# A change to a kernel

A Trainium2 kernel in raw Bass. Each change is traced through the code before it is run; then its result is given, and at the end why.

## The inputs

From the reference program:

~~~python
D_MODEL = 1024
BATCH = 1
SEQ = 2048
DEPTH = 1
DEC_BATCH = 8
DEC_SEQ = 4
PAST_LEN = 2048
PAGE_SIZE = 128
HEAD_DIM = 64
ATT_WIDTH = D_MODEL // 2
ATT_HEADS = ATT_WIDTH // HEAD_DIM
SSM_WIDTH = D_MODEL - ATT_WIDTH
SSM_CH = 16
SSM_GROUPS = SSM_WIDTH // SSM_CH
SSM_STATE = 64
DILATIONS = ((128, 1), (512, 4), (2048, 16))
MAX_SPAN = max(w for w, _ in DILATIONS)
Q_BLOCK = 128
FFN_HIDDEN = -(-8 * D_MODEL // (3 * 256)) * 256
N_MOD = 6
EPS = 1e-6
kernel_name = 'hymba_s5_longnet_decode_step'
~~~

The reference program's inputs, by name, type and shape:

~~~text
x_prompt: float32 [1, 2048, 1024]
x_sample: float32 [8, 4, 1024]
cache_k: float32 [1, 8, 2048, 8, 64]
cache_v: float32 [1, 8, 2048, 8, 64]
state_ssm_re: float32 [1, 8, 32, 64]
state_ssm_im: float32 [1, 8, 32, 64]
c_prompt: float32 [1, 1024]
c_sample: float32 [8, 1024]
norm1_g: float32 [1, 1024]
norm2_g: float32 [1, 1024]
w_ada: float32 [1, 1024, 6144]
b_ada: float32 [1, 6144]
w_in: float32 [1, 1024, 2048]
q_gain: float32 [1, 64]
k_gain: float32 [1, 64]
ssm_a_re: float32 [1, 32, 64]
ssm_a_im: float32 [1, 32, 64]
ssm_log_dt: float32 [1, 32]
ssm_b_re: float32 [1, 32, 64, 16]
ssm_b_im: float32 [1, 32, 64, 16]
ssm_c_re: float32 [1, 32, 16, 64]
ssm_c_im: float32 [1, 32, 16, 64]
ssm_d: float32 [1, 512]
w_glu: float32 [1, 512, 512]
attn_out_g: float32 [1, 512]
ssm_out_g: float32 [1, 512]
w_out: float32 [1, 1024, 1024]
w_gate: float32 [1, 1024, 2816]
w_up: float32 [1, 1024, 2816]
w_down: float32 [1, 2816, 1024]
~~~

## The kernel

This version passes the check below. Parts that the changes do not touch are left out, as marked.

~~~python
import concourse.bass as bass
from concourse import mybir
from contextlib import ExitStack
import math
F32 = mybir.dt.float32
F32R = mybir.dt.float32r
ALU = mybir.AluOpType
ACT = mybir.ActivationFunctionType
AX = mybir.AxisListType
D = 1024
SEQ = 2048
NB, TS = 8, 4
NS = NB * TS
ROWS = SEQ + NS
HEADS, HD = 8, 64
AW = HEADS * HD
SW = D - AW
GROUPS, CH, ST = 32, 16, 64
# ... lines 19 to 22 left out
KT = D // 128
class Steps:
    def __init__(self, eng, sem, base=0):
        self.eng, self.sem, self.base, self.n = eng, sem, base, 0
    def did(self, instruction):
        instruction.then_inc(self.sem, 1)
        self.n += 1
    def wait(self):
        self.eng.wait_ge(self.sem, self.base + self.n)
    def link(self, instruction):
        self.did(instruction)
        self.wait()
# ... lines 35 to 38 left out
    def sb(self, name, shape, dt=F32):
        return self.ctx.enter_context(self.nc.sbuf_tensor(name + self.suffix, shape, dt))
    def ps(self, name, shape):
        return self.ctx.enter_context(self.nc.psum_tensor(name + self.suffix, shape, F32))
    def sem(self, name):
        handle = self.ctx.enter_context(self.nc.semaphore(name + self.suffix))
        self.nums.append(handle.num)
        return handle
# ... lines 47 to 59 left out
    def sem2(self, name):
        return [self.sem(f"{name}{p}") for p in range(2)]
class Turn:
    def __init__(self, add, i=None, mult=0):
        self.add, self.i, self.mult = add, i, mult
    def __add__(self, k):
        return Turn(self.add + k, self.i, self.mult)
    def times(self, num, den=1):
        c = self.add // den * num
        return c if self.i is None else self.i * (self.mult // den * num) + c
    @property
    def idx(self):
        return self.times(1)
    def slot(self, n):
        return self.add % n
def run_steps(eng, step, sections, mult):
    for first, end, looped in sections:
        if looped:
            with eng.Fori(0, (end - first) // mult) as i:
                for j in range(mult):
                    step(Turn(first + j, i, mult))
        else:
            for n in range(first, end):
                step(Turn(n))
def lookahead(eng, ahead, behind, tiles, sections):
    ahead(Turn(0))
    def step(n):
        if n.i is not None or n.add + 1 < tiles:
            ahead(n + 1)
        behind(n)
    run_steps(eng, step, sections, 2)
def wait(eng, sem, value):
    if not isinstance(value, int) or value > 0:
        eng.wait_ge(sem, value)
# ... lines 94 to 109 left out
QB = 128
# ... lines 111 to 113 left out
def attention_stage(nc, t, const):
    BLOCKS = SEQ // QB
    STEPS = BLOCKS * len(DILATIONS)
    SCALE = HD ** -0.5
    SECTIONS = ((0, 4, False), (4, 16, True), (16, 20, False), (20, 32, True), (32, 36, False),
                (36, 44, True), (44, 48, False))
# ... lines 120 to 138 left out
        P = Pool_(nc, ctx)
        mask = P.sb("a_mask", [128, 2 * QB])
        gate = P.sb("a_gate", [1, 1])
# ... lines 142 to 146 left out
        pr = P.sb("a_probs", [128, 2, HEADS, 2 * QB])
# ... lines 148 to 176 left out
            def step(n):
                p, r = n.slot(2), n.slot(4)
                wait(sp, kT_ps, n.times(1) - 1)
                sp.dma_start(q[:, p].unsqueeze(1), rows(t["q"], n)).then_inc(qk_loaded[p], 16)
                sp.dma_start(k[:, p].unsqueeze(1), rows(t["k_prompt"], n)).then_inc(qk_loaded[p], 16)
                wait(sp, pv_done, n.times(4) - 8)
                sp.dma_start(v[:, r].unsqueeze(1), rows(t["v_prompt"], n)).then_inc(v_loaded[r], 16)
# ... lines 184 to 206 left out
            def step(n):
                first, last = n.i is None and n.add == 0, n.i is None and n.add == STEPS - 1
                if not first:
                    probs_out(n + -1, 1)
                if not last:
                    keys_out(n + 1)
                if not first:
                    probs_out(n + -1, 3)
                exps(n, 0)
                exps(n, 1)
# ... lines 217 to 266 left out
            def step(n):
                first, last = n.i is None and n.add == 0, n.i is None and n.add == STEPS - 1
                for quad in range(2):
                    if not last:
                        (queries, keys)[quad](n + 1)
                    if not first:
                        probs(n + -1, 2 * quad)
                        probs(n + -1, 2 * quad + 1)
                    scores(n, quad)
                    if not first:
                        values(n + -1, 2 * quad)
                        values(n + -1, 2 * quad + 1)
# ... lines 279 to 317 left out
            def step(n):
                first, last = n.i is None and n.add == 0, n.i is None and n.add == STEPS - 1
                if not last:
                    queries_out(n + 1)
                for quad in range(2):
                    if not first:
                        probs_out(n + -1, 2 * quad)
                    maxima(n, quad)
                if not first:
                    outputs_out(n + -1)
# ... lines 328 to 332 left out
LC = 8
GB = 8
BLKS = GROUPS // GB
NCH = SEQ // LC
HALF = NCH // 128
Z_W, Z_M, Z_C, Z_CJ, Z_T = 0, 2 * GB * 128, 3 * GB * 128, 4 * GB * 128, 5 * GB * 128
Z_COLS = Z_T + 2 * GB * NCH
# ... lines 340 to 342 left out
def bc(ap, shape):
    return ap.broadcast_to(shape)
def front_stage(nc, t, const, keep):
# ... lines 346 to 349 left out
    UG = 2
    UNITS = GROUPS // UG
    OCT = 8
# ... lines 353 to 361 left out
    with ExitStack() as ctx:
        P = Pool_(nc, ctx)
        with ExitStack() as under:
            w_raw = [[under.enter_context(nc.sbuf_tensor(f"p_raw{a}{k}", [128, W2], F32)) for k in range(KT)] for a in range(2)]
            hT_raw = under.enter_context(nc.sbuf_tensor("p_hT_raw", [128, 2, 2, D], F32))
# ... lines 367 to 387 left out
        bA, bJ, b1, b2, bbA, bbJ, cA, cJ = (P.sb("z_" + v, [128, OCT, CH]) for v in ("bA", "bJ", "b1", "b2", "bbA", "bbJ", "cA", "cJ"))
# ... lines 389 to 401 left out
        g0 = hT_raw[:, 1, 0]
        tab = ring[:, 0].rearrange("p (a g k) -> p a g k", a=2, g=UG)
        tt = ring[:, 1, 0:UG * NCH].rearrange("p (g k) -> p g k", g=UG)
        ident, eps, sgn, nsgn = (const[v] for v in ("ident", "eps", "sgn", "nsgn"))
        pw, rho8, z = keep["pw"], keep["rho8"], t["zc"]
# ... lines 407 to 410 left out
        (d_c, d_prm, d_ba, d_mst, d_g, d_x, d_qk, d_v, d_u, d_sA, d_sg, d_zc, d_zw, d_zm) = (
            P.sem("p_" + v) for v in ("dc", "dprm", "dba", "dmst", "dg", "dx", "dqk", "dv", "du", "dsA", "dsg",
                                      "dzc", "dzw", "dzm"))
# ... lines 414 to 421 left out
        (s_dve, s_pool, s_ep, s_w, s_cm, s_wt, s_wTo, s_mp, s_m, s_tab) = (P.sem("z_" + v) for v in (
            "dve", "pool", "ep", "w", "cm", "wt", "wTo", "mp", "m", "tab"))
# ... lines 424 to 708 left out
        def _(dve):
# ... lines 710 to 767 left out
            for i in range(7):
                er, ei = ep[:, i, 0, :], ep[:, i, 1, :]
                last = cmul(ep[:, i + 1, 0, :], ep[:, i + 1, 1, :], er, ei, er, ei, q)
# ... lines 771 to 798 left out
            def octet(o, ps):
                gs = slice(o * OCT, (o + 1) * OCT)
# ... lines 801 to 818 left out
                dve.tensor_scalar(cJ[:, :, :].rearrange("p g c -> p (g c)"), ps[:, 128:256], -1.0, None, ALU.mult).then_inc(s_small, 1)
                dve.wait_ge(s_small, o + 1)
            def unit(u):
                l = UG * (u % 4)
                gs, gg = slice(l, l + UG), slice(u * UG, (u + 1) * UG)
                pr, pi = (bc(pwR[:, a, gs, :].unsqueeze(3), [128, UG, LC, CH]) for a in range(2))
# ... lines 825 to 835 left out
                pr, pi = (bc(pw[:, a, gg, :].unsqueeze(3), [128, UG, LC + 1, CH]) for a in range(2))
# ... lines 837 to 839 left out
                dve.wait_ge(d_zc, 32 * u)
# ... lines 841 to 847 left out
            def toeplitz_out(u):
                j = UG * (u % 2)
                dve.wait_ge(s_mp, u + 1)
                if u >= 2 and u % 2 == 0:
                    dve.wait_ge(d_zm, 16 * LC * (u // 2))
                dve.tensor_copy(m_sb[:, j:j + UG, CH:], psY[0:CH, 0:UG * 128].rearrange("p (g x) -> p g x", x=128)[:, :, CH:])
                for g in range(UG):
                    last = dve.scalar_tensor_tensor(m_sb[:, j + g, 0:CH], ident[0:CH, 0:CH], dT[:, u * UG + g:u * UG + g + 1],
                                                    psY[0:CH, g * 128:g * 128 + CH], ALU.mult, ALU.add)
                last.then_inc(s_m, 1)
# ... lines 858 to 861 left out
            dve.scalar_tensor_tensor(A[:, :], out_ps[:, D:W2], 1.0, g0, ALU.add, ALU.mult).then_inc(scaled, 1)
# ... lines 863 to 872 left out
            for n in range(T):
# ... lines 874 to 890 left out
                dve.tensor_tensor(qk[0:r, :].rearrange("p (a d) -> p a d", d=HD),
                                  out_ps[0:r, 0:2 * AW].rearrange("p (a d) -> p a d", d=HD),
                                  hss[0:r, 2, :].unsqueeze(2).broadcast_to([r, 2 * HEADS, HD]), ALU.mult).then_inc(qk_normed, 1)
# ... lines 894 to 900 left out
        def _(pool):
            st = Steps(pool, s_pool)
            pool.dma_start(din[:, :], t["ssm_d"].rearrange("(g c) -> g c", c=CH)).then_inc(d_gain, 16)
# ... lines 904 to 908 left out
            st.did(pool.memset(zeros[:, :], 0.0))
            st.link(pool.memset(first[:, :], 0.0))
            for c in range(4):
                st.did(pool.memset(first[32 * c:32 * c + 1, :], 1.0))
            st.wait()
            def gained(n):
                r = rows(n)
                pool.wait_ge(qk_normed, n + 1)
                v = qk[0:r, :].rearrange("p (j a d) -> p j a d", j=2, d=HD)
                g = gqk[0:r, :].rearrange("p (j d) -> p j d", j=2).unsqueeze(2).broadcast_to([r, 2, HEADS, HD])
                pool.tensor_tensor(v, v, g, ALU.mult).then_inc(qk_gained, 1)
            def powers(half):
                gs = slice(16 * half, 16 * half + 16)
                if half:
                    pool.wait_ge(s_tab, UNITS // 2)
                for f in range(2):
                    st.did(pool.memset(ab[:, f, 0, :, 0:1], 1.0))
                    st.did(pool.memset(ab[:, f, 1, :, 0:1], 0.0))
                st.wait()
                for i in range(4):
                    m = 1 << i
                    for f in range(2):
                        er, ei = (bc(ep[:, 4 * f + i, a, gs].unsqueeze(2), [128, 16, m]) for a in range(2))
# ... lines 932 to 936 left out
                        last = pool.tensor_tensor(q1, s, er, ALU.mult)
                    st.link(last)
                    for f in range(2):
                        q0, q1 = (ring[:, 1, (2 * f + j) * 128:(2 * f + j) * 128 + 16 * m].rearrange("p (g m) -> p g m", m=m) for j in range(2))
                        pool.tensor_tensor(ab[:, f, 0, :, m:2 * m], ab[:, f, 0, :, m:2 * m], q0, ALU.subtract)
                        last = pool.tensor_tensor(ab[:, f, 1, :, m:2 * m], ab[:, f, 1, :, m:2 * m], q1, ALU.add)
                    st.link(last)
            def table(v):
                l = (UG * v) % 16
                low = [bc(ab[:, 0, a, l:l + UG, :].unsqueeze(2), [128, UG, 16, 16]) for a in range(2)]
                high = [bc(ab[:, 1, a, l:l + UG, :].unsqueeze(3), [128, UG, 16, 16]) for a in range(2)]
# ... lines 948 to 952 left out
                pool.tensor_tensor(o[0], o[0], q, ALU.subtract)
# ... lines 954 to 956 left out
                pool.wait_ge(s_tab, v + 1)
                zb, g = z[v // 4], (v % 4) * UG
                pool.dma_start(zb[:, Z_T:Z_COLS].rearrange("p (a g k) -> p a g k", a=2, g=GB)[:, :, g:g + UG, :], tab).then_inc(d_zt, 16)
            pool.wait_ge(d_gain, 48)
            done = 0
            for n in range(T):
                gained(n)
                if n == 0:
                    for b in range(BLKS):
                        pool.dma_start(z[b][:, Z_M:Z_C].rearrange("p (g x) -> p g x", x=128), bc(zeros[:, :].unsqueeze(1), [128, GB, 128])).then_inc(d_zero, 16)
                if n % 4 == 1 and n // 4 + 1 < GROUPS // OCT:
                    pool.wait_ge(s_small, n // 4 + 1)
                    load_octet(pool, n // 4 + 1)
                if n == POOL_FIRST - 1:
                    pool.wait_ge(s_pair, 2 * KT)
                    pool.wait_ge(s_ep, 1)
                    powers(0)
                if n >= POOL_FIRST:
                    upto = min(UNITS, UNITS * (n - POOL_FIRST + 1) // (T - 1 - POOL_FIRST))
                    while done < upto:
                        if done == UNITS // 2:
                            powers(1)
                        table(done)
# ... lines 980 to 1203 stand in the diff
def sample_buffers(nc, P):
    return {"kt": P.sb("b_k", [128, S_RING, S_TILES, AW]), "vt": P.sb("b_v", [128, S_RING, S_TILES, AW]),
            "kn": P.sb("b_kn", [S_NEW, S_RING, AW]), "vn": P.sb("b_vn", [S_NEW, S_RING, AW]),
            "d_k": [P.sem(f"b_dk{x}") for x in range(S_RING)], "d_v": [P.sem(f"b_dv{x}") for x in range(S_RING)]}
def load_sample(sp, t, buf, n, which):
    p = n % S_RING
    name, new, dst, dstn, sem = (("cache_k", "k_new", "kt", "kn", "d_k"), ("cache_v", "v_new", "vt", "vn", "d_v"))[which]
    dst, dstn, sem, seq = buf[dst], buf[dstn], buf[sem][p], t[name][n]
    sp.dma_start(dst[:, p, 0:TS, :], seq.rearrange("(n d) c -> n d c", d=16)[:, 0:TS, :]).then_inc(sem, 16)
    sp.dma_start(dst[:, p, TS:2 * TS, :], seq[PAST - 512:, :].rearrange("(n d) c -> n d c", d=4)).then_inc(sem, 16)
    sp.dma_start(dst[:, p, 2 * TS, :], seq[PAST - 128:, :]).then_inc(sem, 16)
    rows = bass.AP(t[new].tensor, n * TS * AW, [[0, 3], [AW, TS], [1, AW]])
    sp.dma_start(dstn[:, p, :], rows).then_inc(sem, 16)
def sample_attention_stage(nc, t, const):
    COLS = S_TILES * 128 + S_NEW
    BANKS = ((0, 512), (512, 1024), (1024, COLS))
    PAIRS = AW // 128
    GT = S_TILES + 1
    ROWS8 = 2 * TS
    BY_ACT, BY_DVE = (0, 1, 2, 3, 6, 8), (4, 5, 7, 9)
    SCALE = HD ** -0.5
    with ExitStack() as ctx:
        P = Pool_(nc, ctx)
        buf = const["sample"]
# ... lines 1228 to 1232 left out
        pr = P.sb("b_pr", [128, COLS])
# ... lines 1234 to 1237 left out
        gate = P.sb("b_gate", [1, 1])
        ps_t = [P.ps(f"b_ps_t{x}", [128, 512]) for x in range(3)]
        ps_s = [P.ps(f"b_ps_s{x}", [128, 512]) for x in range(3)]
        ps_p = P.ps("b_ps_p", [128, 512])
        ps_o = P.ps("b_ps_o", [128, 512])
        (d_q, d_mask, made, qTp, qz_made, kTp, kTa, kTd, scored, masked, s_top, shift, exped, pTp, pTs, pvp, rd, omd, d_o) = (P.sem("b_" + x) for x in (
# ... lines 1244 to 1247 left out
        def turned_out(eng, i):
            n, g = divmod(i, GT)
# ... lines 1250 to 1256 left out
        def keys_src(i):
            g = i % GT
            w = 128 if g < S_TILES else S_NEW
            return ps_t[i % 3][:, 0:PAIRS * w].rearrange("p (j k) -> p j k", j=PAIRS)
# ... lines 1261 to 1279 left out
        def _(pool):
# ... lines 1281 to 1285 left out
            last = mask[0:32, 2 * TS * 128:S_TILES * 128]
# ... lines 1287 to 1297 left out
        def _(pe):
            ident = const["ident"]
            rows8 = ident[:, :].rearrange("p (j i) -> p j i", i=32)[:, :, 0:ROWS8]
            def transposes(n):
                p = n % S_RING
                pe.wait_ge(d_k[p], 64 * (n // S_RING + 1))
                for g in range(GT):
                    i = n * GT + g
                    if i >= 3:
                        turned_out(pe, i - 3)
                    elif i == 0:
                        pe.wait_ge(qz_made, 1)
                    for j in range(PAIRS):
                        cols = slice(j * 128, (j + 1) * 128)
                        if g < S_TILES:
                            mm = pe.transpose(ps_t[i % 3][:, cols], kt[:, p, g, cols], ident[:, :])
                        else:
                            mm = pe.transpose(ps_t[i % 3][:, j * S_NEW:(j + 1) * S_NEW], kn[:, p, cols], ident[0:S_NEW, 0:S_NEW])
                    mm.then_inc(kTp, 1)
# ... lines 1317 to 1333 left out
            def values(n):
# ... lines 1335 to 1339 left out
                for g in range(GT):
                    k = 128 if g < S_TILES else S_NEW
                    for j in range(PAIRS):
                        cols = slice(j * 128, (j + 1) * 128)
# ... lines 1344 to 1361 left out
        def _(act):
            def keys_out(n, gs):
                for g in gs:
# ... lines 1365 to 1368 left out
                    act.activation(keys_dst(g), keys_src(i), ACT.Copy).then_inc(kTa, 1)
            keys_out(0, BY_ACT)
            for n in range(NB):
# ... lines 1372 to 1376 left out
                act.activation(pr[:, :], pr[:, :], ACT.Exp, scale=SCALE, bias=ntop[:, :], accum_out=den[:, :]).then_inc(exped, 1)
# ... lines 1378 to 1381 left out
                act.activation(outs[:, n, :], ps_o[:, 0:128], ACT.Copy, scale=rden[:, :]).then_inc(omd, 1)
        @block.vector
        def _(dve):
# ... lines 1385 to 1393 left out
            for e in range(2):
                half = slice(e * HD, (e + 1) * HD)
                last = dve.tensor_copy(qz[half, :, :, e:ROWS8:2].rearrange("p n j t -> p j n t"),
# ... lines 1397 to 1424 left out
def mix_stage(nc, t, const):
    TILES = SEQ // 128 + 1
    SECTIONS = ((0, 1, False), (1, TILES - 4, True), (TILES - 4, TILES, False))
    KS = SW // 128
    NP = len(DILATIONS)
    with ExitStack() as ctx:
        P = Pool_(nc, ctx)
# ... lines 1432 to 1434 left out
        g2 = P.sb("c_g2", [128, D])
# ... lines 1436 to 1461 left out
        d_w, d_g = P.sem("c_dw"), P.sem("c_dg")
        d_a, d_x, d_1, d_h = P.sem2("c_da"), P.sem2("c_dx"), P.sem2("c_d1"), const["h2_stored"]
# ... lines 1464 to 1473 left out
        def _(sp):
# ... lines 1475 to 1487 left out
            for k in range(KT):
                name, at = ("attn_out_g", k) if k < AW // 128 else ("ssm_out_g", k - AW // 128)
# ... lines 1490 to 1500 left out
            def step(n):
                p, r = n.slot(2), rows_of(n)
                if exists(n + 3):
                    sp.wait_ge(ymd, n.times(1) + 2)
                    sp.wait_ge(merged, n.times(1) + 2)
                    load_a(n + 3)
                sp.wait_ge(x1d, n.times(1) + 1)
                if exists(n + 2):
                    load_x(n + 2)
                sp.dma_start(t["x1"][tile_rows(n), :], x1[0:r, p]).then_inc(d_1[p], 16)
# ... lines 1511 to 1521 left out
            def step(n):
                r, j = rows_of(n), 1 if is_sample(n) else 0
                pool.wait_ge(s_dve, n.times(1) + 1)
                pool.tensor_tensor(h2[0:r, :], h2[0:r, :], B2[0:r, j], ALU.add).then_inc(h2d, 1)
                if n.i is not None or n.add > 0:
                    store_h(n + -1)
# ... lines 1528 to 1573 left out
            def step(n):
                last = n.i is None and n.add == TILES - 1
                if not last:
                    gates(n + 1)
                project(n)
                if n.i is not None or n.add > 0:
                    normed_T(n + -1)
                if not last:
                    merged_T(n + 1)
# ... lines 1583 to 1623 left out
            def step(n):
                r, p = rows_of(n), n.slot(2)
                last = n.i is None and n.add == TILES - 1
                if not last:
                    ahead(n + 1)
                if n.i is not None or n.add > 0:
                    halves(n + -1)
                if not last:
                    mT_out(n + 1)
                act.wait_ge(x1d, n.times(1) + 1)
                act.wait_ge(oasq, (n.times(2) + 4) if not last else 2 * TILES)
                act.activation(junk[0:r, :], x1[0:r, p], ACT.Square, accum_out=s2[0:r, 0:1]).then_inc(x1sq, 1)
                act.wait_ge(x1sq, n.times(1) + 1)
                act.activation(s2[0:r, 1:2], s2[0:r, 0:1], ACT.Sqrt, scale=1.0 / D, bias=const["eps"][0:r, :]).then_inc(r2, 1)
# ... lines 1638 to 1692 left out
            def step(n):
                r, p, j = rows_of(n), n.slot(2), 1 if is_sample(n) else 0
                last = n.i is None and n.add == TILES - 1
                if not last:
                    ahead(n + 1)
                dve.wait_ge(wo, n.times(1) + 1)
                wait(dve, d_1[p], n.times(16, 2))
                dve.tensor_tensor(x1[0:r, p], ps_w[0:r, :], gate1[0:r, j], ALU.mult).then_inc(s_mul, 1)
                dve.wait_ge(d_x[p], n.times(16, 2) + 16)
                dve.wait_ge(s_mul, n.times(1) + 1)
                dve.tensor_tensor(x1[0:r, p], x1[0:r, p], x[0:r, p], ALU.add).then_inc(x1d, 1)
                if n.i is not None or n.add > 0:
                    halves(n + -1)
                if not last:
                    mT_out(n + 1)
                dve.wait_ge(r2, n.times(1) + 1)
                dve.reciprocal(s2[0:r, 2:3], s2[0:r, 1:2]).then_inc(s_rec, 1)
                dve.wait_ge(s_rec, n.times(1) + 1)
                wait(dve, hTp, n.times(1))
                dve.scalar_tensor_tensor(h2[0:r, :], x1[0:r, p], s2[0:r, 2:3], A2[0:r, j], ALU.mult, ALU.mult).then_inc(s_dve, 1)
# ... lines 1713 to 1718 left out
FCUTS = (((0, 512),), ((0, 512),), ((0, 512),), ((0, 272), (272, 544)))
# ... lines 1720 to 1725 left out
def ffn_stage(nc, t, const):
    UBASE = [HC * sum(len(c) for c in FCUTS[:b]) for b in range(FB + 1)]
    TILES = [[(j * 128, 128) for j in range(4)] + ([(416, NS)] if FW[b] > 512 else []) for b in range(FB)]
# ... lines 1729 to 1742 left out
        bank = down_bank(b, h, j)
# ... lines 1744 to 1764 left out
        P = Pool_(nc, ctx, "_f")
# ... lines 1766 to 1773 left out
        ps = [P.ps(f"f_ps{x}", [128, 512]) for x in range(8)]
        d_h = [P.sem(f"f_dh{k}") for k in range(KT)]
        d_raw = [P.sem(f"f_draw{x}") for x in range(RAW)]
        d_g, d_x, d_y = P.sem("f_dg"), P.sem("f_dx"), P.sem("f_dy")
        (w_hi, w_lo, w_used, gated, upped, silued, product, a_hi, a_lo, down, turned, added) = (P.sem("f_" + v) for v in (
            "w_hi", "w_lo", "w_used", "gated", "upped", "silued", "product", "a_hi", "a_lo", "down", "scaled", "added"))
        d_m = const["windows_moved"]
# ... lines 1781 to 1963 left out
    ident = P.sb("ident", [128, 128])
    eps = P.sb("eps", [128, 1])
    sgn = P.sb("sgn", [128, 1])
    nsgn = P.sb("nsgn", [128, 1])
    turn = P.sb("turn", [128, 128])
# ... lines 1969 to 1997 left out
        P = Pool_(nc, ctx)
        const = constants(nc, P)
        const.update(o_stored=P.sem2("o_stored"), h2_stored=P.sem2("h2_stored"), windows_moved=P.sem("windows_moved"),
                     **{"pool_" + v: P.sem("pool_" + v) for v in ("bias", "gain", "octet", "zero", "table")})
        keep = {"pw": P.sb("keep_pw", [128, 2, GROUPS, LC + 1]), "rho8": P.sb("keep_rho8", [128, GROUPS]), **const}
# ... lines 2003 to 2042 left out
~~~

## The check

Each version is built for the chip and then run in the instruction-level simulator with its race detector on. The run must end, and the outputs must be finite and agree with the reference within bounds. A version can fail by a data race, a semaphore race, a deadlock, NaN or inf, wrong values, a read of memory that it has not written, or a refusal by the build. The simulator fills memory that was never written with NaN and refuses most reads of bytes that still belong to an earlier tile. The race detector takes semaphore waits and drains, with what follows from them, as order. Queue order serves between TensorE's matmuls and transposes, except in the row-tile case below; on another engine it does not order a compute instruction's write after an earlier compute instruction's read, whatever the distance. It also counts as data races, when nothing orders them, two engines on one PSUM bank and 32-partition quadrant, reads included; two matmuls from different row tiles of one tiling mode into one bank and quadrant; and two Pool instructions in which different Q7 cores both read or both write the same 16 partitions, the cores being counted from each operand's start partition. A wait on an engine's compute instruction covers its earlier compute instructions. Most reads of SBUF or PSUM bytes last written under another tensor's name are refused, padding included.

## Change 1, to the kernel above

~~~diff
--- before.py
+++ after.py
@@ -980,224 +980,229 @@
                         done += 1
             pool.wait_ge(d_zt, 16 * UNITS)
 def state_space_stage(nc, t, const, keep):
+    UT = 4
+    AHEAD_T, AHEAD_V = 3, 2
+    WIDE = NCH + NB
     with ExitStack() as ctx:
         P = Pool_(nc, ctx)
         zc = P.sb("y_zc", [128, 2, Z_COLS])
-        u = P.sb("y_u", [128, HALF, LC, 128])
-        uS = P.sb("y_uS", [NB, LC, 128])
-        ug = P.sb("y_ug", [128, HALF, GB, LC, CH])
-        uSg = P.sb("y_uSg", [NB, GB, LC, CH])
-        hin = P.sb("y_hin", [NB * GB, 4, ST])
-        uT = P.sb("y_uT", [128, GB, NCH])
-        uTS = P.sb("y_uTS", [128, GB, NB])
+        u = P.sb("y_u", [128, 2, HALF, LC, 128])
+        uS = P.sb("y_uS", [NB, TS, SW])
+        ug = P.sb("y_ug", [128, 2, HALF, GB, LC, CH])
+        uSg = P.sb("y_uSg", [NB, GROUPS, LC, CH])
+        hin = P.sb("y_hin", [128, 2, 4, ST])
+        uT = P.sb("y_uT", [128, UT, WIDE])
         g1 = P.sb("y_g1", [128, 2, NCH])
         g2 = P.sb("y_g2", [128, 2, NCH])
         G = P.sb("y_G", [128, 2, NCH])
         H = P.sb("y_H", [128, 2, 2, NCH + 1])
-        fin = P.sb("y_fin", [128, 2, GB])
-        finT = P.sb("y_finT", [GB, 128])
-        y = P.sb("y_y", [128, HALF, LC, 128])
-        yS = P.sb("y_yS", [NB, TS, 128])
-        h0 = P.sb("y_h0", [128, 2, GB, NB])
-        ha = P.sb("y_ha", [128, 2, GB, NB])
-        hl = P.sb("y_hl", [128, NB, GB])
-        hsT = P.sb("y_hsT", [NB * GB, 128])
-        rho = P.sb("y_rho", [128, GB])
-        p4 = P.sb("y_p4", [128, 2, GB])
-        gate = P.sb("y_gate", [1, 1])
-        ps_u = P.ps("y_ps_u", [128, 2048])
-        ps_v = [P.ps(f"y_ps_v{x}", [128, 512]) for x in range(2)]
+        fin = P.sb("y_fin", [128, 2, GROUPS])
+        finT = P.sb("y_finT", [GROUPS, 128])
+        y = P.sb("y_y", [128, HALF, LC, SW])
+        yS = P.sb("y_yS", [NB, TS, SW])
+        h0 = P.sb("y_h0", [128, 2, GROUPS, NB])
+        ha = P.sb("y_ha", [128, 2, GROUPS, NB])
+        hl = P.sb("y_hl", [128, NB, GROUPS])
+        hsT = P.sb("y_hsT", [128, 2, 128])
+        ps_t = [P.ps(f"y_ps_t{x}", [128, 512]) for x in range(2)]
+        ps_v = [[P.ps(f"y_ps_v{x}{a}", [128, 512]) for a in range(2)] for x in range(2)]
         ps_y = [P.ps(f"y_ps_y{x}", [128, 512]) for x in range(2)]
-        d_zc = P.sem2("y_dzc")
-        (d_u, d_h, d_y, d_f, zeroed, uTp, uTa, uTd, uSs, v_ps, gmul, gsum, scanned, turned, yp, ya, s_blk, finp, fino,
-         h0s, hsp, hso, s_dve, s_pe_hs, grouped) = (P.sem("y_" + x) for x in (
-             "du", "dh", "dy", "df", "zero", "uTp", "uTa", "uTd", "uSs", "vp", "gm", "gs", "sc", "tu", "yp", "ya", "blk", "fp", "fo",
-             "h0s", "hsp", "hso", "dve", "peh", "gr"))
+        d_w, d_t, d_m = (P.sem2("y_" + x) for x in ("dw", "dt", "dm"))
+        d_u = [P.sem(f"y_du{x}") for x in range(BLKS)]
+        (d_us, d_h, d_y, d_f, zeroed, grouped, trp, uTs, v_ps, gmul, gsub, hl_made, scanned, turned, fin_made, yp, ya, hinp, h0s, h0t, has, hlp, finp, tails) = (
+            P.sem("y_" + x) for x in ("dus", "dh", "dy", "df", "zero", "gr", "trp", "uTs", "vp", "gm", "gs", "hlm", "sc", "tu", "fm", "yp", "ya",
+                                      "hinp", "h0s", "h0t", "has", "hlp", "finp", "tails"))
         block = ctx.enter_context(nc.Block())
         up = t["u"][0:SEQ, :].rearrange("(h k s) c -> k h s c", h=HALF, s=LC)
         us = t["u"][SEQ:ROWS, :].rearrange("(b s) c -> b s c", s=TS)
         yp_d = t["y"][0:SEQ, :].rearrange("(h k s) c -> k h s c", h=HALF, s=LC)
         ys_d = t["y"][SEQ:ROWS, :].rearrange("(b s) c -> b s c", s=TS)
-        SECTIONS = ((0, BLKS, True),)
+        def states(name):
+            return t[name].rearrange("b g n -> (b g) n").rearrange("(r p) n -> p r n", p=128)
+        def channels(g):
+            return slice(g * CH, (g + 1) * CH)
+        def tables(g):
+            b, j = divmod(g, GB)
+            return zc[:, b % 2, Z_T:Z_COLS].rearrange("p (a g k) -> p a g k", a=2, g=GB)[:, :, j, :]
+        def part(g, at):
+            b, j = divmod(g, GB)
+            return zc[:, b % 2, at + j * 128:at + (j + 1) * 128]
         @block.sync
         def _(sp):
-            def constants_in(n):
-                sp.dma_start(zc[:, n.slot(2)].unsqueeze(1), t["zc"].rearrange("b p x -> p b x")[:, bass.ds(n.idx, 1), :]).then_inc(d_zc[n.slot(2)], 16)
-            def step(n):
-                cols = bass.ds(n.times(128), 128)
-                wait(sp, yp, n.times(GB) - GB)
-                constants_in(n)
-                wait(sp, grouped, n.times(1))
+            def load_u(b):
                 for h in range(HALF):
-                    sp.dma_start(u[:, h], up[:, h, :, cols]).then_inc(d_u, 16)
-                sp.dma_start(uS[:, TS:, :], us[:, :, cols]).then_inc(d_u, 16)
-                wait(sp, uTp, n.times(1))
-                for j, name in enumerate(("state_ssm_re", "state_ssm_im", "state_ssm_im", "state_ssm_re")):
-                    for b in range(NB):
-                        sp.dma_start(hin[b * GB:(b + 1) * GB, j, :], t[name][b, bass.ds(n.times(GB), GB), :]).then_inc(d_h, 16)
-            step(Turn(0))
-            step(Turn(1))
-            run_steps(sp, step, ((2, BLKS, True),), 2)
+                    sp.dma_start(u[:, b % 2, h], up[:, h, :, b * 128:(b + 1) * 128]).then_inc(d_u[b], 16)
+            def load_zc(b):
+                for c0, c1, sem in ((Z_W, Z_M, d_w), (Z_T, Z_COLS, d_t), (Z_M, Z_T, d_m)):
+                    sp.dma_start(zc[:, b % 2, c0:c1], t["zc"][b, :, c0:c1]).then_inc(sem[b % 2], 16)
+            load_u(0)
+            for j, name in enumerate(("state_ssm_re", "state_ssm_im", "state_ssm_im", "state_ssm_re")):
+                sp.dma_start(hin[:, :, j, :], states(name)).then_inc(d_h, 16)
+            sp.dma_start(uS[:, :, :], us).then_inc(d_us, 16)
+            load_zc(0)
+            load_u(1)
+            load_zc(1)
+            for b in range(BLKS):
+                if b + 2 < BLKS:
+                    sp.wait_ge(grouped, b + 1)
+                    load_u(b + 2)
+                    sp.wait_ge(fin_made, GB * (b + 1))
+                    sp.wait_ge(yp, GB * (b + 1))
+                    load_zc(b + 2)
+                sp.wait_ge(ya, GB * (b + 1))
+                cols = slice(b * 128, (b + 1) * 128)
+                for h in range(HALF):
+                    sp.dma_start(yp_d[:, h, :, cols], y[:, h, :, cols]).then_inc(d_y, 16)
+            sp.dma_start(ys_d, yS[:, :, :]).then_inc(d_y, 16)
+            sp.wait_ge(tails, 2)
+            for j, name in enumerate(("ssm_re_sample", "ssm_im_sample")):
+                sp.dma_start(states(name), hsT[:, :, j * ST:(j + 1) * ST]).then_inc(d_f, 16)
+            for j, name in enumerate(("ssm_re_prompt", "ssm_im_prompt")):
+                sp.dma_start(t[name], finT[:, j * ST:(j + 1) * ST]).then_inc(d_f, 16)
+            sp.wait_ge(d_y, 16 * (HALF * BLKS + 1))
+            sp.wait_ge(d_f, 64)
         @block.gpsimd
         def _(pool):
             pool.memset(uSg[:, :, 0:TS, :], 0.0)
             pool.memset(H[:, :, :, 0:1], 0.0).then_inc(zeroed, 1)
-            def step(n):
-                tabs = zc[:, n.slot(2), Z_T:Z_COLS].rearrange("p (a g k) -> p a g k", a=2, g=GB)
-                pool.wait_ge(d_zc[n.slot(2)], n.times(16, 2) + 16)
-                for g in range(GB):
-                    q, at = g % 2, n.times(GB) + g
-                    pool.wait_ge(scanned, at + 1)
-                    wait(pool, yp, at - (g > 0))
-                    if g == 0:
-                        wait(pool, finp, n.times(1))
-                    last = pool.tensor_tensor(fin[:, :, g:g + 1], tabs[:, :, g, NCH - 1:NCH],
-                                              bc(G[:, q, NCH - 1:NCH].unsqueeze(1), [128, 2, 1]), ALU.mult)
-                    if g == GB - 1:
-                        last.then_inc(s_blk, 1)
-                    pool.tensor_tensor(H[:, q, 0, 1:], tabs[:, 0, g, :], G[:, q, :], ALU.mult)
-                    pool.tensor_tensor(H[:, q, 1, 1:], tabs[:, 1, g, :], G[:, q, :], ALU.mult).then_inc(turned, 1)
-            run_steps(pool, step, SECTIONS, 2)
+            for g in range(GROUPS):
+                q, tabs = g % 2, tables(g)
+                if g % GB == 0:
+                    pool.wait_ge(d_t[g // GB % 2], 16 * (g // GB // 2 + 1))
+                pool.wait_ge(scanned, g + 1)
+                if g >= 2:
+                    pool.wait_ge(yp, g - 1)
+                pool.tensor_tensor(H[:, q, 0, 1:], tabs[:, 0, :], G[:, q, :], ALU.mult)
+                pool.tensor_tensor(H[:, q, 1, 1:], tabs[:, 1, :], G[:, q, :], ALU.mult).then_inc(turned, 1)
+                pool.tensor_tensor(fin[:, :, g:g + 1], tabs[:, :, NCH - 1:NCH], bc(G[:, q, NCH - 1:NCH].unsqueeze(1), [128, 2, 1]),
+                                   ALU.mult).then_inc(fin_made, 1)
         @block.scalar
         def _(act):
-            act.wait_ge(zeroed, 1)
-            def step(n):
-                cols = bass.ds(n.times(128), 128)
-                wait(act, uTp, n.times(1))
-                act.wait_ge(d_u, n.times(48) + 48)
+            def turned_in(g):
+                act.wait_ge(trp, g + 1)
+                if g >= UT:
+                    act.wait_ge(yp, g - UT + 1)
+                act.activation(uT[:, g % UT, :], ps_t[g % 2][:, 0:WIDE], ACT.Copy).then_inc(uTs, 1)
+            def group(b):
+                act.wait_ge(d_u[b], 16 * HALF)
+                if b >= 2:
+                    act.wait_ge(trp, GB * (b - 1))
+                if b == 0:
+                    act.wait_ge(d_us, 16)
+                    act.activation(uSg[:, :, TS:, :].rearrange("p g s c -> p s g c"), uS[:, :, :].rearrange("p s (g c) -> p s g c", g=GROUPS), ACT.Copy)
                 for h in range(HALF):
-                    act.activation(ug[:, h].rearrange("p g s c -> p s g c"), u[:, h].rearrange("p s (g c) -> p s g c", g=GB), ACT.Copy)
-                act.activation(uSg[:, :, TS:, :].rearrange("p g s c -> p s g c"),
-                               uS[:, TS:, :].rearrange("p s (g c) -> p s g c", g=GB), ACT.Copy).then_inc(grouped, 1)
-                act.wait_ge(uTp, n.times(1) + 1)
-                wait(act, yp, n.times(GB))
-                act.activation(uT[:, 0:4, :].rearrange("p g k -> p (g k)"), ps_u[:, 0:1024], ACT.Copy).then_inc(uTa, 1)
-                act.wait_ge(d_y, n.times(48))
-                for g in range(GB):
-                    act.wait_ge(yp, n.times(GB) + g + 1)
-                    ps = ps_y[g % 2]
-                    act.activation(y[:, :, :, g * CH:(g + 1) * CH], ps[:, 0:256].rearrange("p (h s c) -> p h s c", h=HALF, s=LC), ACT.Gelu_apprx_tanh)
-                    act.activation(yS[:, :, g * CH:(g + 1) * CH], ps[0:NB, 256:256 + TS * CH].rearrange("p (s c) -> p s c", s=TS),
-                                   ACT.Gelu_apprx_tanh).then_inc(ya, 1)
-                act.wait_ge(ya, n.times(GB) + GB)
-                for h in range(HALF):
-                    act.dma_start(yp_d[:, h, :, cols], y[:, h]).then_inc(d_y, 16)
-                act.dma_start(ys_d[:, :, cols], yS[:, :, :]).then_inc(d_y, 16)
-                rows = bass.ds(n.times(GB), GB)
-                act.wait_ge(fino, n.times(1) + 1)
-                act.dma_start(t["ssm_re_prompt"][rows, :], finT[:, 0:ST]).then_inc(d_f, 16)
-                act.dma_start(t["ssm_im_prompt"][rows, :], finT[:, ST:]).then_inc(d_f, 16)
-                act.wait_ge(hso, n.times(1) + 1)
-                for j, name in enumerate(("ssm_re_sample", "ssm_im_sample")):
-                    for b in range(NB):
-                        act.dma_start(t[name][b, rows, :], hsT[b * GB:(b + 1) * GB, j * ST:(j + 1) * ST]).then_inc(d_f, 16)
-            run_steps(act, step, SECTIONS, 2)
-            act.wait_ge(d_y, 48 * BLKS)
-            act.wait_ge(d_f, 16 * (2 + 2 * NB) * BLKS)
+                    last = act.activation(ug[:, b % 2, h].rearrange("p g s c -> p s g c"), u[:, b % 2, h].rearrange("p s (g c) -> p s g c", g=GB), ACT.Copy)
+                last.then_inc(grouped, 1)
+            group(0)
+            for g in range(AHEAD_T):
+                turned_in(g)
+            for g in range(GROUPS):
+                if g % GB == 2 and g // GB + 1 < BLKS:
+                    group(g // GB + 1)
+                if g + AHEAD_T < GROUPS:
+                    turned_in(g + AHEAD_T)
+                act.wait_ge(yp, g + 1)
+                ps = ps_y[g % 2]
+                act.activation(y[:, :, :, channels(g)], ps[:, 0:256].rearrange("p (h s c) -> p h s c", h=HALF, s=LC), ACT.Gelu_apprx_tanh)
+                act.activation(yS[:, :, channels(g)], ps[0:NB, 256:256 + TS * CH].rearrange("p (s c) -> p s c", s=TS),
+                               ACT.Gelu_apprx_tanh).then_inc(ya, 1)
         @block.tensor
         def _(pe):
-            pe.wait_ge(zeroed, 1)
-            def step(n):
-                Z = zc[:, n.slot(2)]
-                w = lambda a, g: Z[:, Z_W + (a * GB + g) * 128:Z_W + (a * GB + g + 1) * 128]
-                m = lambda g: Z[:, Z_M + g * 128:Z_M + (g + 1) * 128]
-                c = lambda g: Z[:, Z_C + g * 128:Z_C + (g + 1) * 128]
-                cJ = lambda g: Z[:, Z_CJ + g * 128:Z_CJ + (g + 1) * 128]
-                ident = const["ident"]
-                pe.wait_ge(d_h, n.times(16 * 4 * NB) + 16 * 4 * NB)
-                wait(pe, ya, n.times(GB))
-                pe.wait_ge(grouped, n.times(1) + 1)
-                wait(pe, hso, n.times(1))
-                wait(pe, fino, n.times(1))
-                for g in range(GB):
-                    for h in range(HALF):
-                        pe.transpose(ps_u[:, g * NCH + h * 128:g * NCH + (h + 1) * 128], ug[:, h, g].rearrange("p s c -> p (s c)"), ident[:, :])
-                for g in range(GB):
-                    pe.transpose(ps_y[0][:, g * NB:(g + 1) * NB], uSg[:, g].rearrange("p s c -> p (s c)"), ident[0:NB, 0:NB])
-                for a in range(2):
-                    mm = pe.transpose(ps_y[1][:, a * 64:(a + 1) * 64], hin[:, 2 * a:2 * a + 2, :].rearrange("p a n -> p (a n)"),
-                                      ident[0:NB * GB, 0:NB * GB])
-                mm.then_inc(uTp, 1)
-                def v(g):
-                    at = n.times(GB) + g
-                    wait(pe, gmul, at - (g > 0))
+            ident = const["ident"]
+            def transposes(g):
+                pe.wait_ge(grouped, g // GB + 1)
+                if g >= 2:
+                    pe.wait_ge(uTs, g - 1)
+                else:
+                    pe.wait_ge(zeroed, 1)
+                bank = ps_t[g % 2]
+                for h in range(HALF):
+                    pe.transpose(bank[:, h * 128:(h + 1) * 128], ug[:, g // GB % 2, h, g % GB].rearrange("p s c -> p (s c)"), ident[:, :])
+                pe.transpose(bank[:, NCH:WIDE], uSg[:, g].rearrange("p s c -> p (s c)"), ident[0:NB, 0:NB]).then_inc(trp, 1)
+            def inputs(g):
+                if g % GB == 0:
+                    pe.wait_ge(d_w[g // GB % 2], 16 * (g // GB // 2 + 1))
+                pe.wait_ge(uTs, g + 1)
+                if g >= 2:
+                    pe.wait_ge(gmul, g - 1)
+                    pe.wait_ge(hl_made, g - 1)
+                j = g % GB
+                pe.matmul(ps_v[g % 2][0][:, 0:WIDE], part(g, Z_W), uT[:, g % UT, :], start=True, stop=True)
+                pe.matmul(ps_v[g % 2][1][:, 0:NCH], part(g, Z_W + GB * 128), uT[:, g % UT, 0:NCH], start=True, stop=True).then_inc(v_ps, 1)
+            def outputs(g):
+                ps, r = ps_y[g % 2], g % UT
+                if g % GB == 0:
+                    pe.wait_ge(d_m[g // GB % 2], 16 * (g // GB // 2 + 1))
+                if g >= 2:
+                    pe.wait_ge(ya, g - 1)
+                else:
+                    pe.wait_ge(h0s, 2)
+                m, c, cJ = part(g, Z_M), part(g, Z_C), part(g, Z_CJ)
+                pe.matmul(ps[0:NB, 256:256 + TS * CH], uT[:, r, NCH:WIDE], m[:, TS * CH:], start=True, stop=False)
+                pe.matmul(ps[0:NB, 256:256 + TS * CH], h0[:, 0, g, :], c[:, 0:TS * CH], start=False, stop=True)
+                pe.wait_ge(turned, g + 1)
+                for h in range(HALF):
+                    o, at = ps[:, h * 128:(h + 1) * 128], slice(h * 128, (h + 1) * 128)
+                    pe.matmul(o, uT[:, r, at], m, start=True, stop=False)
+                    pe.matmul(o, H[:, g % 2, 0, at], c, start=False, stop=False)
+                    mm = pe.matmul(o, H[:, g % 2, 1, at], cJ, start=False, stop=True)
+                mm.then_inc(yp, 1)
+            for g in range(AHEAD_T):
+                transposes(g)
+                if g == 0:
+                    pe.wait_ge(d_h, 64)
                     for a in range(2):
-                        mm = pe.matmul(ps_v[g % 2][:, a * NCH:(a + 1) * NCH], w(a, g), uT[:, g, :], start=True, stop=True)
-                    mm.then_inc(v_ps, 1)
-                def out(g):
-                    at = n.times(GB) + g
-                    ps = ps_y[g % 2]
-                    wait(pe, ya, at - (g > 0))
-                    pe.matmul(ps[0:NB, 256:256 + TS * CH], uTS[:, g, :], m(g)[:, TS * CH:], start=True, stop=False)
-                    pe.matmul(ps[0:NB, 256:256 + TS * CH], h0[:, 0, g, :], c(g)[:, 0:TS * CH], start=False, stop=True)
-                    pe.wait_ge(turned, at + 1)
-                    for h in range(HALF):
-                        o = ps[:, h * 128:(h + 1) * 128]
-                        pe.matmul(o, uT[:, g, h * 128:(h + 1) * 128], m(g), start=True, stop=False)
-                        pe.matmul(o, H[:, g % 2, 0, h * 128:(h + 1) * 128], c(g), start=False, stop=False)
-                        mm = pe.matmul(o, H[:, g % 2, 1, h * 128:(h + 1) * 128], cJ(g), start=False, stop=True)
-                    mm.then_inc(yp, 1)
-                pe.wait_ge(uTa, n.times(1) + 1)
-                pe.wait_ge(uTd, n.times(1) + 1)
-                pe.wait_ge(uSs, n.times(1) + 1)
-                pe.wait_ge(d_zc[n.slot(2)], n.times(16, 2) + 16)
-                v(0)
-                for g in range(GB):
-                    mm = pe.matmul(ps_u[:, g * NB:(g + 1) * NB], w(0, g), uTS[:, g, :], start=True, stop=True)
-                mm.then_inc(h0s, 1)
-                for g in range(GB):
-                    if g + 1 < GB:
-                        v(g + 1)
-                    out(g)
-                pe.wait_ge(s_blk, n.times(1) + 1)
-                pe.matmul(ps_u[0:GB, 512:640], fin[:, 0, :], ident[:, :], start=True, stop=False)
-                pe.matmul(ps_u[0:GB, 512:640], fin[:, 1, :], keep["turn"][:, :], start=False, stop=True).then_inc(finp, 1)
-                pe.wait_ge(hsp, n.times(1) + 1)
-                pe.matmul(ps_u[0:NB * GB, 1024:1152], hl[:, :, :].rearrange("p b g -> p (b g)"), ident[:, :], start=True, stop=True).then_inc(s_pe_hs, 1)
-            run_steps(pe, step, SECTIONS, 2)
+                        for r in range(2):
+                            mm = pe.transpose(ps_y[0][:, a * 256 + r * 128:a * 256 + (r + 1) * 128],
+                                              hin[:, r, 2 * a:2 * a + 2, :].rearrange("p a n -> p (a n)"), ident[:, :])
+                    mm.then_inc(hinp, 1)
+            for g in range(AHEAD_V):
+                inputs(g)
+            for g in range(GROUPS):
+                if g + AHEAD_T < GROUPS:
+                    transposes(g + AHEAD_T)
+                if g + AHEAD_V < GROUPS:
+                    inputs(g + AHEAD_V)
+                if g == GROUPS - 1:
+                    pe.wait_ge(uTs, GROUPS)
+                    pe.wait_ge(hl_made, GROUPS)
+                    for r in range(2):
+                        mm = pe.transpose(ps_t[0][:, r * 128:(r + 1) * 128], hl[:, r * 4:(r + 1) * 4, :].rearrange("p b g -> p (b g)"), ident[:, :])
+                    mm.then_inc(hlp, 1)
+                outputs(g)
+            pe.wait_ge(fin_made, GROUPS)
+            pe.matmul(ps_t[1][0:GROUPS, 0:128], fin[:, 0, :], ident[:, :], start=True, stop=False)
+            pe.matmul(ps_t[1][0:GROUPS, 0:128], fin[:, 1, :], keep["turn"][:, :], start=False, stop=True).then_inc(finp, 1)
         @block.vector
         def _(dve):
-            def step(n):
-                st = Steps(dve, s_dve, n.times(RUN_STEPS))
-                tabs = zc[:, n.slot(2), Z_T:Z_COLS].rearrange("p (a g k) -> p a g k", a=2, g=GB)
-                g0 = bass.ds(n.times(GB), GB)
-                dve.wait_ge(uTp, n.times(1) + 1)
-                wait(dve, yp, n.times(GB))
-                dve.tensor_copy(uT[:, 4:8, :].rearrange("p g k -> p (g k)"), ps_u[:, 1024:2048]).then_inc(uTd, 1)
-                wait(dve, s_pe_hs, n.times(1))
-                dve.tensor_copy(uTS[:, :, :].rearrange("p g b -> p (g b)"), ps_y[0][:, 0:GB * NB])
-                dve.tensor_copy(h0[:, 0], ps_y[1][:, 0:64].rearrange("p (b g) -> p g b", g=GB))
-                dve.tensor_scalar(h0[:, 1], ps_y[1][:, 64:128].rearrange("p (b g) -> p g b", g=GB), keep["nsgn"][:, :], None, ALU.mult).then_inc(uSs, 1)
-                dve.memset(gate[:, :], 0.0)
-                st.did(dve.tensor_copy(rho[:, :], keep["rho8"][:, g0]))
-                for a in range(2):
-                    st.did(dve.tensor_copy(p4[:, a, :], keep["pw"][:, a, g0, TS]))
-                st.wait()
-                dve.wait_ge(uSs, n.times(1) + 1)
-                pr, pi = (bc(p4[:, a, :].unsqueeze(2), [128, GB, NB]) for a in range(2))
-                dve.tensor_tensor(ha[:, 0], pr, h0[:, 0], ALU.mult)
-                st.link(dve.tensor_tensor(ha[:, 1], pi, h0[:, 1], ALU.mult))
-                st.link(dve.tensor_tensor(ha[:, 0], ha[:, 0], ha[:, 1], ALU.add))
-                dve.wait_ge(h0s, n.times(1) + 1)
-                dve.tensor_tensor(hl[:, :, :].rearrange("p b g -> p g b"), ha[:, 0], ps_u[:, 0:GB * NB].rearrange("p (g b) -> p g b", b=NB), ALU.add).then_inc(hsp, 1)
-                dve.wait_ge(d_zc[n.slot(2)], n.times(16, 2) + 16)
-                for g in range(GB):
-                    q, at = g % 2, n.times(GB) + g
-                    dve.wait_ge(v_ps, at + 1)
-                    dve.tensor_tensor(g1[:, q, :], ps_v[q][:, 0:NCH], tabs[:, 0, g, :], ALU.mult)
-                    dve.tensor_tensor(g2[:, q, :], ps_v[q][:, NCH:], tabs[:, 1, g, :], ALU.mult).then_inc(gmul, 1)
-                    dve.wait_ge(gmul, at + 1)
-                    st.link(dve.tensor_tensor(g1[:, q, :], g1[:, q, :], g2[:, q, :], ALU.subtract))
-                    wait(dve, turned, at - (g > 0))
-                    dve.tensor_tensor_scan(G[:, q, :], bc(rho[:, g:g + 1], [128, NCH]), g1[:, q, :], 0.0, ALU.mult, ALU.add).then_inc(scanned, 1)
-                dve.wait_ge(finp, n.times(1) + 1)
-                wait(dve, d_f, n.times(16 * (2 + 2 * NB)))
-                dve.tensor_copy(finT[:, :], ps_u[0:GB, 512:640]).then_inc(fino, 1)
-                dve.wait_ge(s_pe_hs, n.times(1) + 1)
-                dve.tensor_copy(hsT[:, :], ps_u[0:NB * GB, 1024:1152]).then_inc(hso, 1)
-                assert st.n == RUN_STEPS, st.n
-            run_steps(dve, step, SECTIONS, 2)
-RUN_STEPS = 5 + GB
+            dve.wait_ge(hinp, 1)
+            dve.tensor_copy(h0[:, 0], ps_y[0][:, 0:256].rearrange("p (b g) -> p g b", g=GROUPS)).then_inc(h0s, 1)
+            dve.tensor_scalar(h0[:, 1], ps_y[0][:, 256:512].rearrange("p (b g) -> p g b", g=GROUPS), keep["nsgn"][:, :], None, ALU.mult).then_inc(h0s, 1)
+            dve.wait_ge(h0s, 2)
+            pr, pi = (bc(keep["pw"][:, a, :, TS].unsqueeze(2), [128, GROUPS, NB]) for a in range(2))
+            dve.tensor_tensor(ha[:, 0], pr, h0[:, 0], ALU.mult)
+            dve.tensor_tensor(ha[:, 1], pi, h0[:, 1], ALU.mult).then_inc(h0t, 1)
+            dve.wait_ge(h0t, 1)
+            dve.tensor_tensor(ha[:, 0], ha[:, 0], ha[:, 1], ALU.add).then_inc(has, 1)
+            dve.wait_ge(has, 1)
+            for g in range(GROUPS):
+                q, tabs = g % 2, tables(g)
+                if g % GB == 0:
+                    dve.wait_ge(d_t[g // GB % 2], 16 * (g // GB // 2 + 1))
+                dve.wait_ge(v_ps, g + 1)
+                dve.tensor_tensor(g1[:, q, :], ps_v[q][0][:, 0:NCH], tabs[:, 0, :], ALU.mult)
+                dve.tensor_tensor(g2[:, q, :], ps_v[q][1][:, 0:NCH], tabs[:, 1, :], ALU.mult).then_inc(gmul, 1)
+                dve.tensor_tensor(hl[:, :, g], ha[:, 0, g, :], ps_v[q][0][:, NCH:WIDE], ALU.add).then_inc(hl_made, 1)
+                dve.wait_ge(gmul, g + 1)
+                dve.tensor_tensor(g1[:, q, :], g1[:, q, :], g2[:, q, :], ALU.subtract).then_inc(gsub, 1)
+                dve.wait_ge(gsub, g + 1)
+                if g >= 2:
+                    dve.wait_ge(fin_made, g - 1)
+                dve.tensor_tensor_scan(G[:, q, :], bc(keep["rho8"][:, g:g + 1], [128, NCH]), g1[:, q, :], 0.0, ALU.mult, ALU.add).then_inc(scanned, 1)
+            dve.wait_ge(hlp, 1)
+            dve.tensor_copy(hsT[:, :, :].rearrange("p r n -> p (r n)"), ps_t[0][:, 0:256]).then_inc(tails, 1)
+            dve.wait_ge(finp, 1)
+            dve.tensor_copy(finT[:, :], ps_t[1][0:GROUPS, 0:128]).then_inc(tails, 1)
 S_TILES = 9
 S_NEW = 3 * TS
 S_RING = 3
~~~

### Trace

1. The hunk, in its order.
   - Constants: `UT = 4`, `AHEAD_T, AHEAD_V = 3, 2`, `WIDE = 264`.
   - SBUF: `u`, `ug`, `hin`, `uS`, `uSg`, `y`, `yS`, `h0`, `ha`, `hl`, `fin`, `finT`, `hsT` resized. `uT` becomes a ring of four 264-column slots. `uTS`, `rho`, `p4`, `gate` go.
   - PSUM: `ps_t` x2, `ps_v` 2x2, `ps_y` x2.
   - Semaphores: pairs `d_w`, `d_t`, `d_m`; four `d_u`; 24 others.
   - SP: split loads, all stores. Pool: H, then `fin`. ACT: `group`, `turned_in`, Gelu. PE: `transposes`, `inputs`, `outputs`, tails. DVE: h0 prologue, group loop, tails. `RUN_STEPS` goes.

2. Space, per partition. Z_COLS = 5120 + 4096 = 9216, so `zc` 73728; `u` 16384; `uS` 8192; `ug` 16384; `uSg` 16384; `hin` 2048; `uT` 4224; `g1`, `g2`, `G` 6144; `H` 4112; `fin` 256; `finT` 512; `y` 32768; `yS` 8192; `h0`, `ha` 4096; `hl`, `hsT` 2048. The sum is 195472. Printed `keep` and constants add about 3.5 KB, giving about 199000 against about 208 KiB (the Trainium skill's SBUF page). Could the sample ring be live too? Its `kt` and `vt` alone are 110592, which would not have fitted beside the old stage (about 131000), so no. Other live buffers could stand on left-out lines. PSUM: 2 + 4 + 2 = 8 banks, exactly full.

3. Names: the tuple has 24 targets and 24 strings. `d_u` makes y_du0..3, distinct from y_dus. No collision.

4. SP loads. `load_zc` covers 0:2048, 5120:9216 and 2048:5120, the whole row. Can a reload meet an old wait? Slot 0 is refilled for block 2 after `fin_made` 8 and `yp` 8. PE passed `d_w[0]` and `d_m[0]` >= 16 before `yp` 8; Pool passed `d_t[0]` before `fin_made`; DVE passed it before `scanned`, which Pool awaited. The same waits cover all readers of block 0: PE weights by `yp`, DVE tables by `scanned` then `fin_made`, Pool tables by `fin_made`. Block 2 waits for 32. Only one load per semaphore is in flight, so partial counts cannot mix. `d_u[b]` gets 32 and is awaited at 32; `d_h` at its total 64.

5. `u` and `ug`. `load_u(2)` waits `grouped` 1, whose increment sits on the last copy of block 0, covering the first. `group(2)` waits `trp` 8, so all of block 0's transposes have read `ug` slot 0. `group(3)` waits `trp` 16. `uS` and `uSg` are written once; PE waits `grouped` 1 for the ACT half and `zeroed` for the Pool half, before transposes(0).

6. Transposes and `uT`. transposes(g) writes ps_t[g%2] after `uTs` >= g-1, meaning turned_in(g-2) has read it. For g=2 that is uTs 1. turned_in(g) overwrites slot g%4 after `yp` >= g-3, so outputs(g-4) is finished and PE's earlier inputs(g-4) is covered. All 264 columns are written: 128, 128, then the 8 from `uSg`, which needs ident[0:8,0:8]. 1056 bytes stay in one bank. No other row-tile position arises, since every operand starts at partition 0.

7. `ps_v`. inputs(g) fills ps_v[g%2][0] with 264 columns and [1] with 256. For g>=2 it waits `gmul` and `hl_made` >= g-1, so both multiplies and the `hl` add of g-2 have finished reading. DVE waits `v_ps` g+1, put on the second matmul, covering the first.

8. DVE reuse: may g write `g1[q]` before scan(g-2) has read it? Before its writes, g waits only `v_ps`, and inputs(g) is not gated on scan(g-2). However iteration g-1 executed `dve.wait_ge(gmul, g + 1)` with its own index, on an increment that follows scan(g-2) in the DVE stream. That wait covers the engine's earlier compute instructions, so scan(g-2) and the subtract reading `g2` are ordered. Within an iteration, the subtract follows the `gmul` wait and the scan follows the `gsub` wait. This suspicion closes.

9. `G` and `H`. scan(g) overwrites G[q] after `fin_made` >= g-1: Pool's group g-2, both H products and `fin`. Pool overwrites H[q] after `yp` >= g-1, so outputs(g-2) has read it. Column 0 comes from the memset, covered by `turned`. `fin` columns are disjoint. Pool operands are all in SBUF and all start at partition 0, so no two Q7 cores share a partition.

10. `ps_y`. hin transposes fill all 512 columns of ps_y[0]; DVE copies both halves into h0, and outputs(0) waits `h0s` 2. From g=2, `ya` >= g-1 frees the bank; `ya` sits on the second Gelu. The sample accumulation group closes with stop=True before the h=0 `start=True`, and the h=0 group closes before h=1 opens, so clearing the bank's written bits, which the PSUM page says leaves the data, loses no partial sum.

11. Values. `states` maps row b*32+g to r*128+p, so the transposed column is a*256 + b*32 + g; the read `"p (b g) -> p g b"` with g=32 matches. The pairs re,im and im,re keep their order and `nsgn` still scales the second. `pw[:, a, :, TS]` gives [128,32], broadcast to [128,32,8]. `hl[:, :, g]` adds ps_v columns 256:264, which are ordered by b. For r, hl[:, 4r:4r+4, :] flattens to the same rows, so `hsT` and the store through `states` agree. `part(g, Z_W + GB * 128)` is the old w(1, g). `rho8[:, g:g+1]` replaces the copied `rho` directly.

12. Progress, first trip: PE transposes 0 and 1, hin after d_h 64, then transposes(2) needs uTs 1, which ACT gives after trp 1. inputs(0) and (1) need uTs 2. Step 0: inputs(2) needs uTs 3, gmul 1, hl_made 1; DVE gives these after hinp and d_t. outputs(0) needs turned 1, from scanned 1.
   Middle: PE step 5 needs `grouped` 2 for transposes(8); ACT ran group(1) at its g=2. Step 14's inputs(16) needs d_w[0] 32, issued after yp 8. Step 13's transposes(16) needs `grouped` 3; group(2) at ACT g=10 needs trp 8, long past. Step 22's inputs(24) needs the load issued after yp 16; SP's intervening `ya` 8 has been met.
   Last: at g=31 PE waits uTs 32 (turned_in(31) belongs to ACT step 28) and hl_made 32, which needs v_ps 32 from step 29 and DVE's scan(30), which waits fin_made 29. Neither of these two waits depends on outputs(31). No cycle appears.

13. Tails. hl transposes write ps_t[0] and the fin matmuls ps_t[1], both after uTs 32, so ACT no longer reads either. DVE reads ps_t[0] while PE writes ps_t[1]: different banks. `hlp` and `finp` gate the copies; SP waits `tails` 2 before both kinds of state store. Stores of `y` follow `ya` 8(b+1), and columns are never reused. `d_y` totals 9 x 16 and `d_f` 64, matching the final waits.

14. Operand legality: matmuls have at most 264 moving columns, Gelu reads keep partition plus three free dims, and VectorE instructions take one PSUM input. Each tile read is written first under its own name.

15. Forecast: no fault found. The riskiest access is the rewrite of `g1[q]` after scan(g-2), closed by iteration g-1's `gmul` wait. The remaining doubt is SBUF held by left-out lines, with roughly 14000 bytes of slack. The version should pass.

Verdict before the run: it passes the check (chance of passing: 86 in 100).

### Result

The version passed the check. It also gave the right result on a Trainium2 chip.

## Why change 1 passed

A near version failed with a data race:

~~~text
RaceCondition: Single-core race (core 0)
WRITE(y_zc) without proper synchronization with prior op READ(y_zc) which is Pool instruction #348, but this WRITE is only synchronized with Pool instructions through #347. The current op is SDMA packets on HWDGE queue of SP (qSPDynamicHW) engines 0,1,2,3,4,5,6,7,8,9,10,11,12,13,14,15 (#290 on engine 0).
Prior Instruction I-4699 :  PL TensorTensor out=[dt.float32@y_fin_set+15:[[64, 128], [32, 2]]] in=[dt.float32@y_zc_set+16383:[[18432, 128], [2048, 2]], dt.float32@y_G_set+511:[[512, 128], [0, 2], [1, 1]]] op=AluOpType.mult  update:S[y_fm]++1
[cut]
~~~

From that version to this one:

~~~diff
--- before.py
+++ after.py
@@ -1043,9 +1043,9 @@
             load_u(1)
             load_zc(1)
-            for b in range(2, BLKS):
-                sp.wait_ge(grouped, b)
-                load_u(b)
             for b in range(BLKS):
                 if b + 2 < BLKS:
+                    sp.wait_ge(grouped, b + 1)
+                    load_u(b + 2)
+                    sp.wait_ge(fin_made, GB * (b + 1))
                     sp.wait_ge(yp, GB * (b + 1))
                     load_zc(b + 2)
~~~

The delicate place is the reload of a `zc` slot while Pool still reads it. Pool's last table reader in each group is the `fin` product, issued after the H product that carries `.then_inc(turned, 1)`. For a block's last group, `yp` reaches furthest into Pool through `pe.wait_ge(turned, g + 1)`, and that covers this group's H products but not its `fin`. The path through DVE's `fin_made` waits reaches only earlier groups.

The near version had only `sp.wait_ge(yp, GB * (b + 1))` directly before `load_zc(b + 2)`. Its message names the reader: a Pool TensorTensor writing `y_fin` at +15, with `y_zc` offset 16383 = 9216 + 5120 + 7*256 + 255. That is slot 1, group 15, last column. The write is `load_zc(3)`, the only write to slot 1 after `load_zc(1)`, and it was ordered through Pool #347 but not #348.

This version adds `sp.wait_ge(fin_made, GB * (b + 1))`, which is 16 at b = 1. `fin_made` is incremented by the `fin` product itself, so its read is finished. The deciding rule comes from the check's text and the message: a wait on an engine's compute instruction covers that one and its earlier compute instructions, not later ones.

The same hunk moves `load_u(b + 2)` into the loop and loosens its wait from `grouped` b + 2 to b + 1, which still covers the ACT copies that read that slot. The near message does not concern this move.

The trace in hindsight. The forecast was right. Step 4 decided it: it asks for `fin_made` 8 as well as `yp` 8 and assigns Pool's table reads to `fin_made`; a read of that kind, in block 1, raced in the near version. Step 15 nevertheless ranked the `g1` rewrite as riskiest.

Two steps contain false words. Step 12, "PE transposes 0 and 1, hin after d_h 64": the `hin` transposes stand under `if g == 0`, so they come after transposes(0) and before transposes(1). Step 8, "g waits only `v_ps`": at g = 0, 8, 16 and 24 there is a `d_t` wait too. Neither changes a conclusion.

The slack of about 14000 bytes in step 15 would not count buffers on left-out lines; the pass settles that the kernel fits.

To carry over. When a double-buffered DMA reload is released through another engine's semaphore, check that the last reader on each engine comes no later than the instruction whose increment that chain rests on; a reader issued after it is not covered by that chain and needs other order, such as its own wait.
